# A change to a kernel

A Trainium2 kernel in raw Bass. Each change is traced through the code before it is run; then its result is given, and at the end why.

## The inputs

From the reference program:

~~~python
D_MODEL = 1024
BATCH = 1
SEQ = 512
DEPTH = 1
DEC_BATCH = 8
DEC_SEQ = 8
PAST_LEN = 4096
PAGE_SIZE = 128
POOL_WIDTH = D_MODEL // 2
POOL_WINDOWS = (2, 4, 8, 16)
N_POOL_GROUPS = len(POOL_WINDOWS)
POOL_GROUP = POOL_WIDTH // N_POOL_GROUPS
POOL_HIST = max(POOL_WINDOWS) - 1
N_HEADS = 8
HEAD_DIM = 64
ATTN_WIDTH = N_HEADS * HEAD_DIM
MOBA_BLOCK = 256
MOBA_TOPK = 3
Q_BLOCK = 128
ATTN_SCALE = HEAD_DIM ** -0.5
MIX_IN = POOL_WIDTH + 3 * ATTN_WIDTH
MIX_WIDTH = POOL_WIDTH + ATTN_WIDTH
N_GROUPS = 4
EXPERTS_PER_GROUP = 8
N_EXPERTS = N_GROUPS * EXPERTS_PER_GROUP
EXPERT_TOPK = 2
D_FF_EXPERT = D_MODEL // 2
ROW_BLOCK = 128
EPS = 1e-6
kernel_name = 'hymba_pool_moba_hmoe_step'
_drawn_inputs = setup_inputs
def setup_inputs(seed: int = 0) -> dict:
    key = jax.random.key(seed)
    ks = jax.random.split(key, 32)
    f32 = jnp.float32
    D = D_MODEL
    n_pages = PAST_LEN // PAGE_SIZE
    n_used = DEC_BATCH * n_pages
    n_phys = n_used + max(1, n_used // 4)
    def nrm(k, shape, scale):
        return jax.random.normal(k, shape, f32) * scale
    return {
        'x_prompt': nrm(ks[0], (BATCH, SEQ, D), 1.0),
        'x_sample': nrm(ks[1], (DEC_BATCH, DEC_SEQ, D), 1.0),
        'cache_k': nrm(ks[2], (DEPTH, n_phys, PAGE_SIZE, N_HEADS, HEAD_DIM), 1.0),
        'cache_v': nrm(ks[3], (DEPTH, n_phys, PAGE_SIZE, N_HEADS, HEAD_DIM), 1.0),
        'state_pool': nrm(ks[4], (DEPTH, DEC_BATCH, POOL_HIST, POOL_WIDTH), 1.0),
        'page_table': jax.random.permutation(ks[5], n_phys)[:n_used].reshape(DEC_BATCH, n_pages).astype(jnp.int32),
        'c_prompt': nrm(ks[6], (BATCH, D), 1.0),
        'c_sample': nrm(ks[7], (DEC_BATCH, D), 1.0),
        'w_ada': nrm(ks[8], (DEPTH, D, 6 * D), 0.5 * D ** -0.5),
        'b_ada': nrm(ks[9], (DEPTH, 6 * D), 0.01),
        'g_attn_norm': 1.0 + nrm(ks[10], (DEPTH, D), 0.02),
        'w_in': nrm(ks[11], (DEPTH, D, MIX_IN), D ** -0.5),
        'g_q': 1.0 + nrm(ks[12], (DEPTH, HEAD_DIM), 0.02),
        'g_k': 1.0 + nrm(ks[13], (DEPTH, HEAD_DIM), 0.02),
        'w_pool': nrm(ks[14], (DEPTH, N_POOL_GROUPS, POOL_GROUP, POOL_GROUP), POOL_GROUP ** -0.5),
        'pool_scale': 1.0 + nrm(ks[15], (DEPTH, POOL_WIDTH), 0.02),
        'w_out': nrm(ks[16], (DEPTH, MIX_WIDTH, D), MIX_WIDTH ** -0.5),
        'g_ffn_norm': 1.0 + nrm(ks[17], (DEPTH, D), 0.02),
        'w_group': nrm(ks[18], (DEPTH, D, N_GROUPS), D ** -0.5),
        'b_group': nrm(ks[19], (DEPTH, N_GROUPS), 0.01),
        'w_expert': nrm(ks[20], (DEPTH, D, N_EXPERTS), D ** -0.5),
        'b_expert': nrm(ks[21], (DEPTH, N_EXPERTS), 0.01),
        'w_gate': nrm(ks[22], (DEPTH, N_EXPERTS, D, D_FF_EXPERT), D ** -0.5),
        'w_up': nrm(ks[23], (DEPTH, N_EXPERTS, D, D_FF_EXPERT), D ** -0.5),
        'w_down': nrm(ks[24], (DEPTH, N_EXPERTS, D_FF_EXPERT, D), D_FF_EXPERT ** -0.5),
    }
def setup_inputs(seed=0):
    import zlib
    import numpy as np
    out = dict(_drawn_inputs(seed))
    spreads = {}
    factors = {'cache_v': 3.164,
     'b_ada': 3.716,
     'g_attn_norm': 2.992,
     'g_q': 8.0,
     'g_k': 2.809,
     'pool_scale': 8.0,
     'g_ffn_norm': 5.665,
     'b_group': 8.0,
     'b_expert': 31.433}
    for name, (base, spread) in spreads.items():
        noise = np.random.default_rng([zlib.crc32(name.encode()), seed]).standard_normal(out[name].shape)
        drawn = base * np.exp(spread * noise) if base else spread * noise
        out[name] = jnp.asarray(drawn.astype(out[name].dtype))
    for name, factor in factors.items():
        out[name] = (out[name] * factor).astype(out[name].dtype)
    return out
~~~

## The kernel

This version passes the check below. Parts that the changes do not touch are left out, as marked.

~~~python
import concourse.bass as bass
from concourse import mybir
from contextlib import ExitStack
import numpy as np
D = 1024
NP, NB, NQ = 512, 8, 8
NS = NB * NQ
NT = NP + NS
KT = D // 128
NSEQ = 1 + NB
PW, AW, HD, NH = 512, 512, 64, 8
HIST = 15
PAST, PAGE, BLK, TOPK = 4096, 128, 256, 3
NBLK = PAST // BLK
CH = 512
NCH = PAST // CH
PPC = CH // PAGE
NE, FF = 32, 512
RB = 64
MAXBLK = NE + 2 * NT // RB
NOV = MAXBLK - NE
TT = (NT + 127) // 128
# ... lines 23 to 25 left out
US = HIST + NQ
UW = HIST + NP + NB * US
def const_layout():
    at, out = 0, {}
# ... lines 30 to 36 left out
def build_kernel(nc, d, o):
# ... lines 38 to 41 left out
    with ctx:
# ... lines 43 to 48 left out
        xP = wbuf[:, :].rearrange("p (k t) -> p k t", k=KT)
        uxr = sb("uxr", [128, 4 * UW])
        uX = uxr[:, :].rearrange("p (g t) -> p g t", g=4)
        rstd = uxr[:, 0:NT]
        xS = uxr[:, NT:NT + KT * NS].rearrange("p (k t) -> p k t", k=KT)
        hP, hS = sb("hP", [128, KT, NP]), sb("hS", [128, KT, NS])
        mP, mS = hP, hS
        qP, kP = sb("qP", [128, 4, NP]), sb("kP", [128, 4, NP])
        vP = sb("vP", [128, NP // 128, AW])
        qS, kS = sb("qS", [128, 4, NS]), sb("kS", [128, 4, NS])
        vS = sb("vS", [128, AW])
        modT = sb("modT", [128, 6 * KT, NSEQ])
        big = sb("big", [128, PAST + 128 + 33 * 64])
        L = big[:, 0:PAST + 128]
        PT = big[:, PAST + 128:PAST + 128 + 33 * 64].rearrange("p (t c) -> p t c", c=64)
        unused = [big[:, PAST + 128 + BLK * i:PAST + 128 + BLK * (i + 1)] for i in range(8)]
        sq = big[:, 0:KT * NT].rearrange("p (k t) -> p k t", t=NT)
        CL, CW = const_layout()
        cst = sb("cst", [128, CW])
        C = {n: cst[:, a:a + w] for n, (a, w) in CL.items()}
        ones = sb("ones", [128, 128])
# ... lines 70 to 76 left out
        pscale = gcols[:, 2 * KT + 2:2 * KT + 6]
# ... lines 78 to 81 left out
        st = sb("st", [128, 8])
        nmax, gmax_, negm, tot, rinv = (st[:, i:i + 1] for i in range(5))
# ... lines 84 to 91 stand in the diff
        part2 = big[:, 5 * 1024:5 * 1024 + 512]
        zst = [big[:, i * 512:(i + 1) * 512] for i in range(2)]
        B = [ctx.enter_context(nc.psum_tensor(f"bank{i}", [128, 512], f32)) for i in range(8)]
        h2d = nc.dram_tensor("h2d", (2 * NT, 512), f32, kind="Internal").ap()
        y2 = nc.dram_tensor("y2", (2 * (2 * NT + RB), 512), f32, kind="Internal").ap()
        s = {n: sem(n) for n in (
            "small", "x_in", "late_in", "wpool_in", "zeroed", "silu", "ada_part", "ada_copied", "ada_cols",
            "ada_done", "squared", "sums", "rooted", "h_scaled", "h_ready", "zP", "zS", "zS_copied", "zS_turned", "zP_out", "zS_out",
            "hsq", "hsum", "hroot", "normed", "qbd_ready", "pooled", "ypool", "ypool_out",
# ... lines 101 to 112 stand in the diff
        gathered = [sem(f"gathered{i}") for i in range(2)]
        y_back = [sem(f"y_back{i}") for i in range(TT)]
# ... lines 115 to 123 left out
            def then(ins):
                n[0] += 1
                ins.then_inc(sm, 1)
                eng.wait_ge(sm, start + n[0])
# ... lines 128 to 137 left out
        at = [0]
# ... lines 139 to 143 left out
        lg = cut(TT * 36).rearrange("p (t n) -> p t n", t=TT)
        lg8 = cut(TT * 8).rearrange("p (t n) -> p t n", t=TT)
        gtop = cut(TT * 8).rearrange("p (t n) -> p t n", t=TT)
        etop = cut(TT * 8).rearrange("p (t n) -> p t n", t=TT)
        ein = cut(TT * 8).rearrange("p (t n) -> p t n", t=TT)
# ... lines 149 to 156 left out
        wts = sb("wts", [128, 2, TT])
        ek = cut(TT * 2)
# ... lines 159 to 164 stand in the diff
        prod = ri[:, 576:576 + TT * 2 * 32]
        past = ri[:, 1400:1400 + TT * 2 * 8]
        ti = ri[:, 1024:1024 + 300].bitcast(u32)
        gidx = ti[:, 0:TT * 8].rearrange("p (t n) -> p t n", t=TT)
        eidx = ti[:, 40:40 + TT * 8].rearrange("p (t n) -> p t n", t=TT)
        oveif = cut(NOV)
        npf = cut(2)
        nint = sb("nint", [1, 3 + NOV], i32)
# ... lines 173 to 191 left out
        yc = [ring[:, (2 * TT + i) * 1024:(2 * TT + 1 + i) * 1024] for i in range(2)]
# ... lines 193 to 198 left out
        def _(sp):
# ... lines 200 to 219 left out
            def batch_loads(b, unit):
# ... lines 221 to 236 left out
                for c in range(NCH):
# ... lines 238 to 241 left out
                    for g, pg in enumerate(at_):
                        sp.dma_start(vslot[c][:, g, :], d["v"][ds(pg, 1), :, :].rearrange("a p n -> (a p) n"))\
# ... lines 244 to 251 stand in the diff
            sp.wait_ge(s["k_used"], 4 + NB * NCH)
            for u in range(2):
                sp.dma_start(slot[u], w_out[:, :, u * 512:(u + 1) * 512]).then_inc(s[f"wo_full{u}"], 16)
            sp.wait_ge(s["mixP"], 1 + 4)
            sp.wait_ge(s["p_stored"], 1 + 4)
            sp.dma_start(xP[:, :, :], xT[:, :, 0:NP]).then_inc(s["x_back"], 16)
            sp.dma_start(xS[:, :, :], xT[:, :, NP:NT]).then_inc(s["x_back"], 16)
            sp.dma_start(wrt, d["w_route"].rearrange("(k p) n -> p k n", p=128)).then_inc(s["x_back"], 16)
            sp.dma_start(brt, d["b_route"]).then_inc(s["x_back"], 16)
# ... lines 261 to 268 stand in the diff
            load_expert(0, 0)
            sp.wait_ge(s["mixS"], 8)
# ... lines 271 to 285 stand in the diff
                sp.wait_ge(gathered[p], 16 * n_pair + 16)
            for t in range(TT):
# ... lines 288 to 300 left out
        def _(pool):
# ... lines 302 to 317 left out
            for g in range(4):
                src = uX[:, g, :]
                for a in range(g + 1):
# ... lines 321 to 326 left out
                    src = dst
# ... lines 328 to 330 left out
            with pool.Fori(0, 4) as j:
                pool.wait_ge(s["p_logits"], 8 * j + 1)
                pool.sem_inc(s["settle"], 1)
                for k, (dst, src) in enumerate(((pslope, C["slopes"][:, ds(2 * j, 2)]),
# ... lines 335 to 337 left out
                    if k == 3:
                        pool.wait_ge(s["mixP"], j + 1)
                        pool.sem_inc(s["settle"], 1)
# ... lines 341 to 349 stand in the diff
            for p in range(2):
                gather(p)
# ... lines 352 to 356 left out
                    pool.sem_inc(s["settle"], 1)
# ... lines 358 to 360 left out
                    pool.sem_inc(s["settle"], 1)
                    pool.indirect_dma_start(y2, bass.IndirectOffsetOnAxis(six[p][:, :], 0), Yo[p], None)\
                        .then_inc(y_scat[p], 16)
        def norm_roots(act, sq_s, sum_s, root_s):
            for k in range(KT):
                act.activation(sq[:, k, 0:NP], xP[:, k, :], ACT.Square)
                act.activation(sq[:, k, NP:NT], xS[:, k, :], ACT.Square).then_inc(sq_s, 1)
            act.wait_ge(sum_s, 2)
            act.activation(rstd[:, 0:NP], B[4][:, :], ACT.Sqrt, scale=1.0 / D, bias=C["eps"])
            act.activation(rstd[:, NP:NT], B[5][:, 0:NS], ACT.Sqrt, scale=1.0 / D, bias=C["eps"]).then_inc(root_s, 1)
# ... lines 371 to 375 left out
        def norm_pe(pe, sq_s, sum_s):
            for k in range(KT):
                pe.wait_ge(sq_s, k + 1)
                p_ = pe.matmul(B[4][:, :], ones[:, :], sq[:, k, 0:NP], start=k == 0, stop=k == KT - 1)
                s_ = pe.matmul(B[5][:, 0:NS], ones[:, :], sq[:, k, NP:NT], start=k == 0, stop=k == KT - 1)
            p_.then_inc(sum_s, 1)
            s_.then_inc(sum_s, 1)
        def norm_scale(dve, then, scaled_s, g, scale, shift):
# ... lines 384 to 391 left out
            for k in range(KT):
                dve.scalar_tensor_tensor(hP[:, k, :], xP[:, k, :], coef[:, k, 0:1], rstd[:, 0:NP],
                                         ALU.mult, ALU.mult).then_inc(scaled_s, 1)
        uxs = uX[:, :, HIST + NP:UW].rearrange("p g (b t) -> p g b t", b=NB)
        pieces = [(qS[:, :, :].rearrange("p j t -> p (j t)"), 0), (kS[:, :, :].rearrange("p j t -> p (j t)"), 1)]
        pieces += [(qP[:, m, :], 0) for m in range(4)] + [(kP[:, m, :], 1) for m in range(4)]
        hsq, hrt = ([vP[:, i + a, :] for i in range(2)] for a in (0, 2))
# ... lines 399 to 407 stand in the diff
        scale_of = {points[x + 1]: e for e, x in enumerate(start_at)}
        turn_of = {points[min(x + 3, 15)]: e for e, x in enumerate(start_at)}
# ... lines 410 to 413 left out
        def _(act):
# ... lines 415 to 444 left out
            def act_batch(b, extra):
                act.wait_ge(s["o_sum"], b + 1)
                for c in range(NCH):
# ... lines 448 to 450 left out
                    for n in range(2):
                        ins = act.activation(unused[2 * (c % 4) + n], B[c % 2][:, BLK * n:BLK * (n + 1)], ACT.Copy,
# ... lines 453 to 465 left out
                for g in range(NCH):
                    for n in range(2 * g, 2 * g + 2):
                        act.activation(L[:, BLK * n:BLK * (n + 1)], L[:, BLK * n:BLK * (n + 1)], ACT.Exp,
                                       bias=ebias[:, n:n + 1], accum_out=esum[:, n:n + 1]).then_inc(s["probs"], 1)
# ... lines 470 to 485 left out
                act.sem_inc(s["settle"], 1)
# ... lines 487 to 490 left out
            for b in range(4):
                def tiles_out(kind, c):
                    if b >= 2 and kind == "q" and c < 6:
                        if c == 0:
                            act.wait_ge(s["pooled"], 4)
                            act.wait_ge(s["zP_out"], 4 * b)
                        if c >= 2:
# ... lines 498 to 509 stand in the diff
                    act.wait_ge(s["zS_out"], 4)
                    act.wait_ge(s["late_in"], 4 * 16)
                    act.dma_start(o["poolT"].rearrange("(g p) b t -> p g b t", p=128)[:, :, 0, :],
                                  uX[:, :, NP:NP + HIST]).then_inc(s["stored"], 16)
# ... lines 514 to 524 stand in the diff
            act.dma_start(o["v"][0:NP, :].rearrange("(r p) n -> p r n", p=128), vP[:, :, :]).then_inc(s["stored"], 16)
            with act.Fori(4, NB) as b:
                def prompt_step(kind, c):
# ... lines 528 to 535 left out
                    if (kind, c) in exp_of:
# ... lines 537 to 539 left out
                        act.activation(plog[h][:, 0:128 * (i + 1)], plog[h][:, 0:128 * (i + 1)], ACT.Exp,
                                       bias=pst[:, h:h + 1], accum_out=pst[:, 2 + h:3 + h]).then_inc(s["p_exp"], 1)
                    if kind == "e":
                        act.wait_ge(s["mixP"], b - 4 + 2)
                        act.sem_inc(s["settle"], 1)
# ... lines 545 to 553 stand in the diff
                act.activation(h2tok[0:r, t // 2, 512 * (t % 2):512 * (t % 2) + 512], B[t % 2][0:r, :], ACT.Copy)\
                    .then_inc(s["h2_out"], 1)
            for t in range(TT):
                r = min(128, NT - 128 * t)
                act.wait_ge(s["h2_out"], 2 * t + 2)
                act.dma_start(h2d[256 * t:256 * t + 2 * r, :].rearrange("(p h) n -> p (h n)", h=2),
                              h2tok[0:r, t, :]).then_inc(s["h2_stored"], 16)
            act.wait_ge(s["g_exp_in"], 1)
# ... lines 562 to 568 stand in the diff
                    act.wait_ge(s["x_turned"], 2 * i + p + 1)
                    act.activation(XT[p], B[0][:, :], ACT.Copy).then_inc(s["xT_ready"], 1)
                    act.wait_ge(s["gate_up"], 2 * i + p + 1)
                    act.activation(gs[p], B[1][:, 0:256], ACT.Silu).then_inc(s["silu_ready"], 1)
                    act.wait_ge(s["a_turned"], 2 * i + p + 1)
# ... lines 574 to 582 left out
        def _(dve):
# ... lines 584 to 648 left out
                dve.sem_inc(s["settle"], 1)
                then2(dve.max(top8[:, :], gsum[:, :]))
                dve.sem_inc(s["settle"], 1)
# ... lines 652 to 667 left out
                dve.tensor_reduce(tot, esum[:, :], AX.X, ALU.add).then_inc(s["dve3"], 1)
# ... lines 669 to 673 left out
            def pooling(g):
                w = 2 << g
                src = (win1, win2)[g % 2]
# ... lines 677 to 695 left out
            with dve.Fori(4, NB) as b:
                def prompt_step(kind, c):
# ... lines 698 to 706 left out
                    if (kind, c) in score_of:
# ... lines 708 to 713 left out
                        dve.scalar_tensor_tensor(plog[h][:, 0:w], C["causal"][:, NP - w:NP], pslope[:, h:h + 1], B[5][:, 0:w],
                                                 ALU.mult, ALU.add).then_inc(s["p_logits"], 1)
                        dve.wait_ge(s["p_logits"], n + e + 2)
# ... lines 717 to 722 stand in the diff
                    .then_inc(s["res1"], 1)
                dve.wait_ge(s["mixS"], m + 1)
                if m:
                    dve.wait_ge(s["res1"], 2 * m)
                then(dve.tensor_tensor(part[:, 0:NS].rearrange("p (b q) -> p b q", b=NB),
# ... lines 728 to 746 stand in the diff
            then(dve.tensor_tensor(goh, C["iota"][:, 0:4].unsqueeze(1).to_broadcast([128, TT, 4]),
                                   gif.unsqueeze(2).to_broadcast([128, TT, 4]), ALU.is_equal))
            g4 = gtmp.rearrange("p (t g e) -> p t g e", t=TT, g=4)
            then(dve.tensor_tensor(g4, lg[:, :, 4:36].rearrange("p t (g e) -> p t g e", g=4),
# ... lines 751 to 758 stand in the diff
            then(dve.scalar_tensor_tensor(ek2, gif.unsqueeze(2).to_broadcast([128, TT, 2]), 8.0, ek2, ALU.mult, ALU.add))
            hotv = hot.rearrange("p (x e) -> p x e", e=32)
            then(dve.tensor_tensor(hotv, C["iota"][:, 0:NE].unsqueeze(1).to_broadcast([128, 2 * TT, 32]),
                                   ek.unsqueeze(2).to_broadcast([128, 2 * TT, 32]), ALU.is_equal))
# ... lines 763 to 768 stand in the diff
            dve.wait_ge(s["g_exp"], 2)
            then(dve.scalar_tensor_tensor(eden, eex, 1.0, gw, ALU.add, ALU.mult))
            then(dve.reciprocal(wts[:, 0, :], eden))
            then(dve.tensor_tensor(wts[:, 1, :], wts[:, 0, :], eex, ALU.mult))
            dve.wait_ge(s["ranked"], 1)
# ... lines 774 to 803 left out
            then(dve.tensor_scalar(ovt[0:1, 0:NOV // 2], C["two"][0:1, 0:NOV // 2], incl[0:1, 31:32], None, ALU.is_lt))
            then(dve.tensor_reduce(npf[0:1, 1:2], ovt[0:1, 0:NOV // 2], AX.X, ALU.add))
# ... lines 806 to 811 stand in the diff
                                   blk_.unsqueeze(2).to_broadcast([128, 2 * TT, MAXBLK]), ALU.is_equal))
            b0 = blks[:, :, 0, :].rearrange("p (t k) b -> p t k b", k=2)
            then(dve.tensor_tensor(b0, b0, C["valid"].unsqueeze(2).unsqueeze(3).to_broadcast([128, TT, 2, MAXBLK]), ALU.mult))
            pay = C["payload"].rearrange("p (x c) -> p x c", c=2)
            for c in range(2):
# ... lines 817 to 822 stand in the diff
            free = ovt[:, 0:MAXBLK]
            then(dve.tensor_scalar(free, ls[:, 0, :], -1.0, 1.0, ALU.mult, ALU.add))
# ... lines 825 to 832 stand in the diff
                for p in range(2):
                    dve.wait_ge(gathered[p], 16 * i + 16)
                    dve.tensor_scalar(gix[p][:, :], tblS[:, 0, ds(2 * i + (2 + p), 1)], 0, None, ALU.add).then_inc(s["g_staged"], 1)
                    dve.wait_ge(y_scat[p], 16 * i + 16)
                    dve.tensor_scalar(six[p][:, :], tblS[:, 1, ds(2 * i + p, 1)], 0, None, ALU.add).then_inc(s["s_staged"], 1)
                    dve.wait_ge(s["silu_ready"], 2 * i + p + 1)
# ... lines 839 to 870 stand in the diff
            pe.sem_inc(s["turned"], 1)
            pe.sem_inc(s["turned_out"], 1)
            pe.sem_inc(s["newT"], 1)
            pe.sem_inc(s["o_sum"], 1)
            pe.sem_inc(s["o_scaled"], 1)
            pe.sem_inc(s["oT_out"], 1)
            pe.sem_inc(s["mixP"], 1)
# ... lines 878 to 924 left out
            def pe_batch(b, extra):
# ... lines 926 to 970 left out
                pe.transpose(B[2][:, 256:384], On, C["ident"]).then_inc(s["oT"], 1)
            pe.wait_ge(s["h_ready"], KT)
            for b in range(4):
                def tiles(kind, c):
                    if b >= 2 and kind == "q" and 2 <= c < 6:
# ... lines 976 to 981 stand in the diff
                            if b:
                                pe.wait_ge(s["zP_out"], 4 * b)
                        if m == 3:
                            pe.wait_ge(s["zP_out"], 4 * b + 1)
                        for k in range(KT):
# ... lines 987 to 989 left out
                            else:
                                last = pe.matmul(zbank[m][:, :], hP[:, k, 128 * m:128 * m + 128], w2[:, k, :],
# ... lines 992 to 1006 stand in the diff
                    n = 8 * (b - 4)
                    if (kind, c) in turn_of:
# ... lines 1009 to 1035 left out
            for m in range(KT):
                if m % 4 == 0:
                    pe.wait_ge(s[f"wo_full{m // 4}"], 16)
                if m >= 2:
                    pe.wait_ge(s["res1"], 2 * (m - 1))
                for k in range(KT):
                    w = slot[m // 4][:, k, 128 * (m % 4):128 * (m % 4) + 128]
                    a = pe.matmul(B[m % 2][:, :], w, mP[:, k, :], start=k == 0, stop=k == KT - 1)
# ... lines 1044 to 1059 stand in the diff
                if t >= 2:
                    pe.wait_ge(s["h2_out"], t - 1)
                for k in range(4):
# ... lines 1063 to 1082 stand in the diff
                    for c in range(4):
                        last = pe.transpose(B[0][:, 128 * c:128 * c + 128], Xg[p][:, 128 * c:128 * c + 128], C["ident"])
                    last.then_inc(s["x_turned"], 1)
                    xv = XT[p].rearrange("q (c h r) -> q c h r", c=4, h=2)
                    pe.wait_ge(s["xT_ready"], 2 * i + p + 1)
                    for w in range(2):
                        pe.wait_ge(e_full[p][w], 16 * i + 16)
                        wv = eslot[p][w].rearrange("q (k n) -> q k n", k=KT)
                        for k in range(KT):
                            h, c = divmod(k, 4)
# ... lines 1093 to 1098 stand in the diff
                        last = pe.transpose(B[3][:, 128 * c:128 * c + 128], aa[p][:, 128 * c:128 * c + 128], C["ident"])
                    last.then_inc(s["a_turned"], 1)
# ... lines 1101 to 1109 left out
                                             start=k == 0, stop=k == FF // 128 - 1)
                    last.then_inc(s["down"], 1)
# ... lines 1112 to 1122 stand in the diff
    lay, width = const_layout()
    c = np.zeros((128, width), np.float32)
    def put(name, a):
        at, w = lay[name]
# ... lines 1127 to 1148 left out
    tok = 128 * np.arange(TT)[None] + p[:, None]
# ... lines 1150 to 1154 left out
    put("two", np.tile(2 * np.arange(16), (128, 1)))
# ... lines 1156 to 1159 left out
def kernel(**inputs):
# ... lines 1161 to 1165 left out
    cc = _np.ascontiguousarray
# ... lines 1167 to 1171 left out
    arr = {
        "xT": cc(x.T), "cT": cc(c9.T), "consts": constants(), "pages": a["page_table"].reshape(1, -1),
        "b_ada": cc(_np.broadcast_to(cols(a["b_ada"][0])[:, :, None], (128, 6 * KT, NSEQ))),
        "gcols": cc(_np.concatenate([cols(a["g_attn_norm"][0]), cols(a["g_ffn_norm"][0]), gq, gk, cols(a["pool_scale"][0])], 1)),
        "w_ada": a["w_ada"][0], "w_in": a["w_in"][0], "w_out": a["w_out"][0], "w_pool": a["w_pool"][0],
# ... lines 1177 to 1183 stand in the diff
    outs = {"yT": (D, NT), "kT": (AW, NT), "v": (NT, AW), "poolT": (PW, NSEQ, HIST)}
    nc = _bacc.Bacc("TRN2", target_bir_lowering=False, num_devices=1)
# ... lines 1186 to 1194 left out
~~~

## The check

Each version is built for the chip and then run in the instruction-level simulator with its race detector on. The run must end, and the outputs must be finite and agree with the reference within bounds. A version can fail by a data race, a semaphore race, a deadlock, NaN or inf, wrong values, a read of memory that it has not written, or a refusal by the build. The simulator fills memory that was never written with NaN and refuses most reads of bytes that still belong to an earlier tile.

## Change 1, to the kernel above

~~~diff
--- before.py
+++ after.py
@@ -84,8 +84,9 @@
         esum = sb("esum", [128, NBLK + 1])
         On = part[:, 0:128]
         qst = part[:, 128:256].rearrange("p (j c) -> p j c", j=4)
-        wrt = uxr[:, 1536:1536 + KT * 36].rearrange("p (k n) -> p k n", k=KT)
+        wrt = uxr[:, 1536:1536 + KT * 64].rearrange("p (k n) -> p k n", k=KT)
         brt = uxr[:, 2048:2084]
+        zr = uxr[:, 2176:2176 + NT]
         bT = ring[:, 5 * U:5 * U + 6 * KT * NSEQ].rearrange("p (c s) -> p c s", s=NSEQ)
         wpool = hP[:, 4, :].rearrange("p (g n) -> p g n", g=4)
         win1, win2 = (vP[:, :, :].rearrange("p a b -> p (a b)")[:, i * UW:(i + 1) * UW] for i in range(2))
@@ -101,12 +102,11 @@
             "q_staged", "new_scored", "new_out", "k_used", "s_out", "g_summed", "exp_bias", "probs", "turned", "turned_out",
             "newT", "newT_out", "v_used", "o_sum", "rinv_ready", "o_scaled", "oT", "oT_out", "w2_full", "x_back",
             "staged", "p_scores", "p_logits", "p_neg", "p_exp", "p_prob", "p_turned", "p_turned_out", "p_out", "p_stored",
-            "wo_full0", "wo_full1", "mixP", "mixS", "res1", "squared2", "sums2", "rooted2", "h_scaled2", "h2_ready", "h2_turn",
-            "h2_out", "h2_stored", "route_scores", "g_exp_in", "g_exp", "hot", "ranked", "listed", "lists_summed",
-            "n_ready",
-            "g_staged", "s_staged", "x_turned", "xT_ready", "gate_up", "silu_ready", "act_ready", "a_turned",
+            "wo_full0", "wo_full1", "mixP", "mixS", "res1", "squared2", "sq_summed", "sums2", "rooted2", "h_scaled2", "h2_ready", "h2_turn",
+            "h2_out", "h2_stored", "route_parts", "route_copied", "route_scores", "g_exp_in", "g_exp", "hot", "ranked", "listed", "lists_summed",
+            "g_staged", "s_staged", "x_turned", "xT_ready", "gate_done", "gate_up", "count_ready", "silu_ready", "act_ready", "a_turned",
             "aT_ready", "down", "y_out", "w_given", "weighted", "combined", "c_turned", "final", "stored",
-            "dve", "dve2", "dve3", "act", "pool", "pool2", "settle", "bank_cleared")}
+            "dve", "dve2", "dve3", "act", "pool", "pool2", "settle")}
         w_full = [sem(f"w_full{i}") for i in range(4)]
         k_full = [sem(f"k_full{i}") for i in range(4)]
         v_full = [sem(f"v_full{i}") for i in range(8)]
@@ -159,6 +159,7 @@
         hot = cut(TT * 2 * 32)
         hotm = cut(TT * 32).rearrange("p (t e) -> p t e", t=TT)
         cum = cut((TT + 1) * 32).rearrange("p (t e) -> p t e", t=TT + 1)
+        cnt = vP[:, 3, 256:256 + (TT + 1) * 32].rearrange("p (t e) -> p t e", t=TT + 1)
         over, incl, base2 = cut(32), cut(32), cut(32)
         pos, ost, bno, far, blk_ = (cut(TT * 2) for _ in range(5))
         ovt = ri[:, 0:NOV * 32]
@@ -244,8 +245,6 @@
                             .then_inc(v_full[c], 16)
             for b in range(4):
                 batch_loads(b, b)
-            sp.wait_ge(s["zP"], 16)
-            sp.dma_start(wpool, d["w_pool"].rearrange("g p n -> p g n")).then_inc(s["wpool_in"], 16)
             with sp.Fori(4, NB) as b:
                 batch_loads(b, None)
             w_out = d["w_out"].rearrange("(k p) n -> p k n", p=128)
@@ -261,8 +260,10 @@
             wg = d["w_gate"].rearrange("e (k p) n -> e p k n", p=128)
             wu = d["w_up"].rearrange("e (k p) n -> e p k n", p=128)
             wd = d["w_down"].rearrange("e (k p) n -> e p k n", p=128)
-            def load_expert(e, p):
+            def load_expert(e, p, blk=None):
                 for i, (w, k) in enumerate(((wg, KT), (wu, KT), (wd, FF // 128))):
+                    if blk is not None:
+                        sp.wait_ge(s[("gate_done", "gate_up", "down")[i]], blk + 1)
                     sp.dma_start(eslot[p][i].rearrange("q (k n) -> q k n", k=k),
                                  w[ds(e, 1), :, :, :].rearrange("a q k n -> (a q) k n")).then_inc(e_full[p][i], 16)
             sp.wait_ge(s["v_used"], 8 + NB * NCH)
@@ -271,15 +272,13 @@
             load_expert(1, 1)
             with sp.Fori(1, NE // 2 - 1) as i:
                 for p in range(2):
-                    sp.wait_ge(s["down"], 2 * i + p - 1)
-                    load_expert(2 * i + p, p)
-            sp.wait_ge(s["n_ready"], 1)
+                    load_expert(2 * i + p, p, 2 * i + p - 2)
+            sp.wait_ge(s["count_ready"], 1)
             n_pair = sp.value_load(nint[0:1, 0:1], min_val=NE // 2, max_val=MAXBLK // 2)
             with sp.Fori(0, n_pair - (NE // 2 - 1)) as i:
                 for p in range(2):
                     e = sp.value_load(nint[0:1, ds(1 + 2 * i + p, 1)], min_val=0, max_val=NE - 1)
-                    sp.wait_ge(s["down"], 2 * i + (NE + p - 3))
-                    load_expert(e, p)
+                    load_expert(e, p, 2 * i + (NE + p - 4))
             for p in range(2):
                 sp.wait_ge(y_scat[p], 16 * n_pair + 16)
             for p in range(2):
@@ -341,9 +340,9 @@
                     pool.tensor_copy(dst, src).then_inc(s["staged"], 1)
                     pool.wait_ge(s["staged"], 4 * j + k + 1)
                     pool.sem_inc(s["settle"], 1)
-            pool.wait_ge(s["n_ready"], 1)
+            pool.wait_ge(s["count_ready"], 1)
+            n_pair = pool.value_load(nint[0:1, 0:1], min_val=NE // 2, max_val=MAXBLK // 2)
             pool.wait_ge(s["h2_stored"], 16 * TT)
-            n_pair = pool.value_load(nint[0:1, 0:1], min_val=NE // 2, max_val=MAXBLK // 2)
             def gather(p):
                 pool.indirect_dma_start(Xg[p], None, h2d, bass.IndirectOffsetOnAxis(gix[p][:, :], 0)).then_inc(gathered[p], 16)
             pool.wait_ge(s["g_staged"], 2)
@@ -399,9 +398,9 @@
         pool_at = {("q", 2): 0, ("q", 6): 1, ("v", 0): 2, ("v", 4): 3}
         steps = [(h, i) for i in range(4) for h in range(2)]
         zbank = [B[5], B[6], B[7], B[5]]
-        z_at = {("q", 1): (0,), ("q", 3): (1,), ("q", 5): (2,), ("q", 7): (3,)}
-        z_out_at = [{("q", 2): (0,), ("q", 4): (1,), ("q", 6): (2,), ("s", 0): (3,)}] * 3
-        z_out_at += [{("q", 6): (0, 1), ("q", 7): (2,), ("s", 0): (3,)}]
+        z_at = {("q", 3): (0,), ("q", 5): (1,), ("q", 6): (2,), ("q", 7): (3,)}
+        z_out_at = [{("q", 4): (0,), ("q", 6): (1,), ("q", 7): (2,), ("s", 0): (3,)}] * 3
+        z_out_at += [{("q", 6): (0,), ("q", 7): (1, 2), ("s", 0): (3,)}]
         points = [("q", c) for c in range(NCH)] + [("v", c) for c in range(NCH)]
         start_at = [0, 1, 3, 5, 7, 9, 11, 13]
         score_of = {points[x]: e for e, x in enumerate(start_at)}
@@ -498,12 +497,20 @@
                             head_root(4 * (b - 2) + c)
                         if c < 4:
                             head_square(4 * (b - 2) + c + 2)
+                    if b == 3 and kind == "v" and 3 <= c < 7:
+                        g = c - 3
+                        act.wait_ge(s["ypool"], g + 1)
+                        act.activation(mP[:, g, :], B[5 + g % 2][:, :], ACT.Copy, scale=pscale[:, g:g + 1])
+                        act.activation(mS[:, g, :], B[7 - 4 * (g % 2)][:, 0:NS], ACT.Copy, scale=pscale[:, g:g + 1])\
+                            .then_inc(s["ypool_out"], 1)
                     for m in z_out_at[b].get((kind, c), ()):
                         act.wait_ge(s["zP"], 4 * b + m + 1)
                         if b == 3 and m == 0:
                             act.wait_ge(s["normed"], 10)
                         dst = (uX[:, m, HIST:HIST + NP], qP[:, m, :], kP[:, m, :], vP[:, m, :])[b]
                         act.activation(dst, zbank[m][:, :], ACT.Copy).then_inc(s["zP_out"], 1)
+                        if b == 3 and m == 3:
+                            act.dma_start(wpool, d["w_pool"].rearrange("g p n -> p g n")).then_inc(s["wpool_in"], 16)
                 act_batch(b, tiles_out)
                 if b == 0:
                     act.wait_ge(s["zP_out"], 4)
@@ -514,11 +521,6 @@
                     for g in range(4):
                         act.dma_start(o["poolT"][g * 128:(g + 1) * 128, 1:NSEQ, :], uxs[:, g, :, NQ:US])\
                             .then_inc(s["stored"], 16)
-            for g in range(4):
-                act.wait_ge(s["ypool"], g + 1)
-                act.activation(mP[:, g, :], B[5 + g % 2][:, :], ACT.Copy, scale=pscale[:, g:g + 1])
-                act.activation(mS[:, g, :], B[g % 2][:, 0:NS], ACT.Copy, scale=pscale[:, g:g + 1])\
-                    .then_inc(s["ypool_out"], 1)
             act.wait_ge(s["zP_out"], 16)
             act.wait_ge(s["normed"], 10)
             act.dma_start(o["kT"].rearrange("(j p) t -> p j t", p=128)[:, :, 0:NP], kP[:, :, :]).then_inc(s["stored"], 16)
@@ -545,9 +547,17 @@
                         act.activation(mP[:, ds(b, 1), :].rearrange("p a t -> p (a t)"), B[7][:, :], ACT.Copy)\
                             .then_inc(s["p_stored"], 1)
                 act_batch(b, prompt_step)
-            act.wait_ge(s["res1"], 2 * KT)
-            norm_roots(act, s["squared2"], s["sums2"], s["rooted2"])
+            for k in range(KT):
+                act.wait_ge(s["res1"], 2 * k + 2)
+                act.activation(sq[:, k, 0:NP], xP[:, k, :], ACT.Square)
+                act.activation(sq[:, k, NP:NT], xS[:, k, :], ACT.Square).then_inc(s["squared2"], 1)
+            act.wait_ge(s["sums2"], 1)
+            act.activation(rstd[:, 0:NP], B[4][:, :], ACT.Sqrt, scale=1.0 / D, bias=C["eps"])
+            act.activation(rstd[:, NP:NT], B[5][:, 0:NS], ACT.Sqrt, scale=1.0 / D, bias=C["eps"]).then_inc(s["rooted2"], 1)
             norm_shift(act, s["h_scaled2"], s["h2_ready"], 3)
+            act.wait_ge(s["route_parts"], 1)
+            act.activation(zr[:, 0:NP], B[6][:, :], ACT.Copy)
+            act.activation(zr[:, NP:NT], B[7][:, 0:NS], ACT.Copy).then_inc(s["route_copied"], 1)
             for t in range(2 * TT):
                 r = min(128, NT - 128 * (t // 2))
                 act.wait_ge(s["h2_turn"], t + 1)
@@ -562,7 +572,7 @@
             act.activation(gexp, gexp, ACT.Exp).then_inc(s["g_exp"], 1)
             act.wait_ge(s["g_exp_in"], 2)
             act.activation(eex, edif, ACT.Exp).then_inc(s["g_exp"], 1)
-            act.wait_ge(s["n_ready"], 1)
+            act.wait_ge(s["count_ready"], 1)
             n_pair = act.value_load(nint[0:1, 0:1], min_val=NE // 2, max_val=MAXBLK // 2)
             with act.Fori(0, n_pair) as i:
                 for p in range(2):
@@ -717,6 +727,10 @@
                         dve.tensor_reduce(pst[:, h:h + 1], plog[h][:, 0:w], AX.X, ALU.max, negate=True).then_inc(s["p_neg"], 1)
                 dve_batch(b, prompt_step)
             dve.wait_ge(s["x_back"], 64)
+            def sum_squares(k):
+                dve.wait_ge(s["squared2"], k + 1)
+                dve.wait_ge(s["sq_summed"], k)
+                dve.tensor_tensor(sq[:, 0, :], sq[:, 0, :], sq[:, k, :], ALU.add).then_inc(s["sq_summed"], 1)
             for m in range(KT):
                 dve.wait_ge(s["mixP"], 5 + m + 1)
                 dve.scalar_tensor_tensor(xP[:, m, :], B[m % 2][:, :], modT[:, 2 * KT + m, 0:1], xP[:, m, :], ALU.mult, ALU.add)\
@@ -728,19 +742,27 @@
                                        B[2 + m % 2][:, 0:NS].rearrange("p (b q) -> p b q", b=NB),
                                        modT[:, 2 * KT + m, 1:NSEQ].unsqueeze(2).to_broadcast([128, NB, NQ]), ALU.mult))
                 dve.tensor_tensor(xS[:, m, :], xS[:, m, :], part[:, 0:NS], ALU.add).then_inc(s["res1"], 1)
-            dve.memset(B[6][:, :], 0.0).then_inc(s["bank_cleared"], 1)
+                if m >= 2:
+                    sum_squares(m - 1)
+            sum_squares(KT - 1)
             dve.wait_ge(s["rooted2"], 1)
             then(dve.reciprocal(rstd, rstd))
             norm_scale(dve, then, s["h_scaled2"], g2, 4, 3)
             dve.wait_ge(s["stored"], 9 * 16)
             then(dve.memset(lg8, OFF))
+            then(dve.memset(lg, 0.0))
+            then(dve.memset(cnt, 0.0))
             dve.wait_ge(s["route_scores"], 1)
-            then(dve.tensor_tensor(lg, B[6][:, 0:TT * 36].rearrange("p (t n) -> p t n", t=TT),
-                                   brt[:, :].unsqueeze(1).to_broadcast([128, TT, 36]), ALU.add))
+            dve.tensor_tensor(lg[:, 0:TT - 1, :], B[4][:, 0:(TT - 1) * 36].rearrange("p (t n) -> p t n", n=36),
+                              brt[:, :].unsqueeze(1).to_broadcast([128, TT - 1, 36]), ALU.add)
+            then(dve.tensor_tensor(lg[0:NS, TT - 1, :], B[4][0:NS, (TT - 1) * 36:TT * 36], brt[0:NS, :], ALU.add))
             then(dve.tensor_copy(lg8[:, :, 0:4], lg[:, :, 0:4]))
             for t in range(TT):
-                then(dve.max(gtop[:, t, :], lg8[:, t, :]))
-                then(dve.max_index(gidx[:, t, :], gtop[:, t, :], lg8[:, t, :]))
+                ins = dve.max(gtop[:, t, :], lg8[:, t, :])
+            then(ins)
+            for t in range(TT):
+                ins = dve.max_index(gidx[:, t, :], gtop[:, t, :], lg8[:, t, :])
+            then(ins)
             then(dve.tensor_copy(gif, gidx[:, :, 0]))
             dve.tensor_tensor(gexp, lg[:, :, 0:4], gtop[:, :, 0:1].to_broadcast([128, TT, 4]), ALU.subtract)\
                 .then_inc(s["g_exp_in"], 1)
@@ -751,8 +773,11 @@
                                    goh.unsqueeze(3).to_broadcast([128, TT, 4, 8]), ALU.mult))
             then(dve.tensor_reduce(ein, g4.rearrange("p t g e -> p t e g"), AX.X, ALU.add))
             for t in range(TT):
-                then(dve.max(etop[:, t, :], ein[:, t, :]))
-                then(dve.max_index(eidx[:, t, :], etop[:, t, :], ein[:, t, :]))
+                ins = dve.max(etop[:, t, :], ein[:, t, :])
+            then(ins)
+            for t in range(TT):
+                ins = dve.max_index(eidx[:, t, :], etop[:, t, :], ein[:, t, :])
+            then(ins)
             dve.tensor_tensor(edif, etop[:, :, 1], etop[:, :, 0], ALU.subtract).then_inc(s["g_exp_in"], 1)
             ek2 = ek.rearrange("p (t k) -> p t k", k=2)
             then(dve.tensor_copy(ek2, eidx[:, :, 0:2]))
@@ -763,6 +788,8 @@
             h4 = hot.rearrange("p (t k e) -> p t k e", t=TT, k=2)
             then(dve.tensor_tensor(hotm, h4[:, :, 0, :], h4[:, :, 1, :], ALU.add))
             then(dve.tensor_tensor(hotm, hotm, C["valid"].unsqueeze(2).to_broadcast([128, TT, 32]), ALU.mult))
+            for t in range(TT):
+                then(dve.tensor_tensor(cnt[:, t + 1, :], cnt[:, t, :], hotm[:, t, :], ALU.add))
             dve.sem_inc(s["hot"], 1)
             dve.wait_ge(s["g_exp"], 1)
             then(dve.tensor_reduce(gw, gexp, AX.X, ALU.add))
@@ -806,6 +833,7 @@
             then(dve.tensor_scalar(nint[0:1, 0:1], npf[0:1, 1:2], float(NE // 2), None, ALU.add))
             then(dve.tensor_copy(nint[0:1, 1:3], C["iota"][0:1, NE - 2:NE]))
             then(dve.tensor_copy(nint[0:1, 3:3 + NOV], oveif[0:1, :]))
+            dve.sem_inc(s["count_ready"], 1)
             then(dve.tensor_tensor(rows, C["iota"].unsqueeze(1).unsqueeze(1).to_broadcast([128, 2 * TT, 2, RB]),
                                    pos.unsqueeze(2).unsqueeze(2).to_broadcast([128, 2 * TT, 2, RB]), ALU.is_equal))
             then(dve.tensor_tensor(blks[:, :, 0, :], C["iota"][:, 0:MAXBLK].unsqueeze(1).to_broadcast([128, 2 * TT, MAXBLK]),
@@ -817,6 +845,7 @@
                 ins = dve.tensor_tensor(blks[:, :, 1 + c, :], blks[:, :, 0, :],
                                         pay[:, :, c:c + 1].to_broadcast([128, 2 * TT, MAXBLK]), ALU.mult)
                 ins.then_inc(s["listed"], 1)
+            n_pair = dve.value_load(nint[0:1, 0:1], min_val=NE // 2, max_val=MAXBLK // 2)
             dve.wait_ge(s["lists_summed"], 1)
             dve.wait_ge(s["zeroed"], 4)
             ls = B[5][:, 0:3 * MAXBLK].rearrange("p (c b) -> p c b", c=3)
@@ -825,8 +854,6 @@
             then(dve.scalar_tensor_tensor(free, free, C["dump"], ls[:, 2, :], ALU.mult, ALU.add))
             then(dve.tensor_scalar(tblS[:, 0, 0:MAXBLK], ls[:, 1, :], C["half"], None, ALU.add))
             then(dve.tensor_scalar(tblS[:, 1, 0:MAXBLK], free, C["half"], None, ALU.add))
-            dve.sem_inc(s["n_ready"], 1)
-            n_pair = dve.value_load(nint[0:1, 0:1], min_val=NE // 2, max_val=MAXBLK // 2)
             for p in range(2):
                 dve.tensor_copy(gix[p][:, :], tblS[:, 0, p:p + 1]).then_inc(s["g_staged"], 1)
             with dve.Fori(0, n_pair) as i:
@@ -839,32 +866,37 @@
                     dve.tensor_tensor(aa[p], gs[p], B[2][:, 0:256], ALU.mult).then_inc(s["act_ready"], 1)
                     dve.wait_ge(s["down"], 2 * i + p + 1)
                     dve.tensor_copy(Yo[p], B[4 + p][:, :]).then_inc(s["y_out"], 1)
-            for t in range(TT):
+            def combine(t):
                 r = min(128, NT - 128 * t)
                 dve.wait_ge(y_back[t], 32)
                 dve.wait_ge(s["weighted"], t + 1)
                 dve.scalar_tensor_tensor(yc[t % 2][0:r, :], yb[t][1][0:r, :], wts[0:r, 1, t:t + 1], yc[t % 2][0:r, :],
                                          ALU.mult, ALU.add).then_inc(s["combined"], 1)
-                for k in range(KT):
-                    if k % 4 == 0:
-                        dve.wait_ge(s["c_turned"], 2 * t + k // 4 + 1)
-                    src = B[k // 4][:, (k % 4) * 128:(k % 4) * 128 + r]
+            combine(0)
+            for t in range(TT):
+                if t < TT - 1:
+                    combine(t + 1)
+                for f in range(2):
+                    dve.wait_ge(s["c_turned"], 2 * t + f + 1)
+                    bank = B[2 * (t % 2) + f]
                     if t < TT - 1:
-                        x = xP[:, k, 128 * t:128 * t + 128]
-                        dve.scalar_tensor_tensor(x, src, modT[:, 5 * KT + k, 0:1], x, ALU.mult, ALU.add)\
-                            .then_inc(s["final"], 1)
-                    elif k % 4 == 3:
+                        for k in range(4 * f, 4 * f + 4):
+                            x = xP[:, k, 128 * t:128 * t + 128]
+                            dve.scalar_tensor_tensor(x, bank[:, (k % 4) * 128:(k % 4) * 128 + 128], modT[:, 5 * KT + k, 0:1], x,
+                                                     ALU.mult, ALU.add).then_inc(s["final"], 1)
+                    else:
+                        if f:
+                            dve.wait_ge(s["final"], KT * t + f)
                         add = part[:, 0:4 * NS].rearrange("p (k b q) -> p k b q", k=4, b=NB)
                         then(dve.tensor_tensor(
-                            add, B[k // 4][:, :].rearrange("p (k t) -> p k t", k=4)[:, :, 0:NS]
-                            .rearrange("p k (b q) -> p k b q", b=NB),
-                            modT[:, 5 * KT + k - 3:5 * KT + k + 1, 1:NSEQ].unsqueeze(3).to_broadcast([128, 4, NB, NQ]), ALU.mult))
-                        dve.tensor_tensor(xS[:, k - 3:k + 1, :], xS[:, k - 3:k + 1, :],
+                            add, bank[:, :].rearrange("p (k t) -> p k t", k=4)[:, :, 0:NS].rearrange("p k (b q) -> p k b q", b=NB),
+                            modT[:, 5 * KT + 4 * f:5 * KT + 4 * f + 4, 1:NSEQ].unsqueeze(3).to_broadcast([128, 4, NB, NQ]), ALU.mult))
+                        dve.tensor_tensor(xS[:, 4 * f:4 * f + 4, :], xS[:, 4 * f:4 * f + 4, :],
                                           part[:, 0:4 * NS].rearrange("p (k t) -> p k t", k=4), ALU.add).then_inc(s["final"], 1)
-                        dve.wait_ge(s["final"], t * KT + k // 4 + 1)
         @block.tensor
         def _(pe):
             pe.sem_inc(s["ada_part"], 4)
+            pe.sem_inc(s["sq_summed"], 1)
             pe.sem_inc(s["ada_done"], 2)
             pe.sem_inc(s["s_out"], 2)
             pe.sem_inc(s["g_summed"], 2)
@@ -976,6 +1008,17 @@
                         if c == 2:
                             pe.wait_ge(s["new_out"], b + 1)
                         head_sum(4 * (b - 2) + c)
+                    if b == 3 and kind == "v" and 2 <= c < 6:
+                        g = c - 2
+                        if g == 0:
+                            pe.wait_ge(s["pooled"], 4)
+                            pe.wait_ge(s["zP_out"], 16)
+                            pe.wait_ge(s["wpool_in"], 16)
+                        if g >= 2:
+                            pe.wait_ge(s["ypool_out"], g - 1)
+                        pe.matmul(B[5 + g % 2][:, :], wpool[:, g, :], uX[:, g, HIST:HIST + NP], start=True, stop=True)
+                        pe.matmul(B[7 - 4 * (g % 2)][:, 0:NS], wpool[:, g, :], uxs[:, g, :, HIST:US], start=True, stop=True)\
+                            .then_inc(s["ypool"], 1)
                     for m in z_at.get((kind, c), ()):
                         if m == 0:
                             pe.wait_ge(s["w2_full"], 16 * (b + 1))
@@ -992,15 +1035,6 @@
                                                  start=k == 0, stop=k == KT - 1)
                         last.then_inc(s["zP"], 1)
                 pe_batch(b, tiles)
-            pe.wait_ge(s["pooled"], 4)
-            pe.wait_ge(s["zP_out"], 16)
-            pe.wait_ge(s["wpool_in"], 16)
-            for g in range(4):
-                if g >= 2:
-                    pe.wait_ge(s["ypool_out"], g - 1)
-                pe.matmul(B[5 + g % 2][:, :], wpool[:, g, :], uX[:, g, HIST:HIST + NP], start=True, stop=True)
-                pe.matmul(B[g % 2][:, 0:NS], wpool[:, g, :], uxs[:, g, :, HIST:US], start=True, stop=True)\
-                    .then_inc(s["ypool"], 1)
             pe.wait_ge(s["ypool_out"], 4)
             with pe.Fori(4, NB) as b:
                 def prompt_step(kind, c):
@@ -1044,16 +1078,24 @@
                     b_ = pe.matmul(B[2 + m % 2][:, 0:NS], w, mS[:, k, :], start=k == 0, stop=k == KT - 1)
                 a.then_inc(s["mixP"], 1)
                 b_.then_inc(s["mixS"], 1)
-            norm_pe(pe, s["squared2"], s["sums2"])
-            pe.wait_ge(s["h2_ready"], KT)
-            pe.wait_ge(s["h_scaled2"], 1)
-            pe.wait_ge(s["bank_cleared"], 1)
+            pe.wait_ge(s["sq_summed"], KT)
+            pe.matmul(B[4][:, :], ones[:, :], sq[:, 0, 0:NP], start=True, stop=True)
+            pe.matmul(B[5][:, 0:NS], ones[:, :], sq[:, 0, NP:NT], start=True, stop=True).then_inc(s["sums2"], 1)
             def tok(k, t):
                 return hP[:, k, 128 * t:128 * t + 128] if t < 4 else hS[:, k, :]
+            pe.wait_ge(s["h_scaled2"], 1)
+            for k in range(KT):
+                pe.wait_ge(s["h2_ready"], k + 1)
+                h = k % 2
+                pe.matmul(B[6][64 * h:64 * h + 64, :], wrt[:, k, :], hP[:, k, :], start=k < 2, stop=k >= KT - 2)
+                last = pe.matmul(B[7][64 * h:64 * h + 64, 0:NS], wrt[:, k, :], hS[:, k, :], start=k < 2, stop=k >= KT - 2)
+            last.then_inc(s["route_parts"], 1)
+            pe.wait_ge(s["route_copied"], 1)
             for t in range(TT):
                 r = min(128, NT - 128 * t)
-                for k in range(KT):
-                    last = pe.matmul(B[6][0:r, 36 * t:36 * t + 36], tok(k, t), wrt[:, k, :], start=k == 0, stop=k == KT - 1)
+                for h in range(2):
+                    last = pe.matmul(B[4][0:r, 36 * t:36 * t + 36], zr[64 * h:64 * h + 64, 128 * t:128 * t + r],
+                                     C["ident"][64 * h:64 * h + 64, 64 * h:64 * h + 36], start=h == 0, stop=h == 1)
             last.then_inc(s["route_scores"], 1)
             for t in range(2 * TT):
                 r = min(128, NT - 128 * (t // 2))
@@ -1063,20 +1105,16 @@
                     last = pe.transpose(B[t % 2][0:r, 128 * k:128 * k + 128], tok(4 * (t % 2) + k, t // 2), C["ident"])
                 last.then_inc(s["h2_turn"], 1)
             pe.wait_ge(s["hot"], 1)
-            for t in range(TT):
-                for a in range(t + 1):
-                    pe.matmul(B[7][:, 32 * t:32 * t + 32], C["before"] if a == t else ones[:, :], hotm[:, a, :],
-                              start=a == 0, stop=a == t)
-            for a in range(TT):
-                last = pe.matmul(B[7][:, 32 * TT:32 * TT + 32], ones[:, :], hotm[:, a, :], start=a == 0, stop=a == TT - 1)
-            last.then_inc(s["ranked"], 1)
+            pe.matmul(B[7][:, 0:32 * TT], ones[:, :], cnt[:, 0:TT, :].rearrange("p t e -> p (t e)"), start=True, stop=False)
+            pe.matmul(B[7][:, 0:32 * TT], C["before"], hotm.rearrange("p t e -> p (t e)"), start=False, stop=True)
+            pe.matmul(B[7][:, 32 * TT:32 * TT + 32], ones[:, :], cnt[:, TT, :], start=True, stop=True).then_inc(s["ranked"], 1)
+            pe.wait_ge(s["count_ready"], 1)
+            n_pair = pe.value_load(nint[0:1, 0:1], min_val=NE // 2, max_val=MAXBLK // 2)
             pe.wait_ge(s["listed"], 2)
             for x in range(2 * TT):
                 last = pe.matmul(B[5][:, 0:3 * MAXBLK], rows[:, x, :, :].rearrange("p h r -> p (h r)"),
                                  blks[:, x, :, :].rearrange("p c b -> p (c b)"), start=x == 0, stop=x == 2 * TT - 1)
             last.then_inc(s["lists_summed"], 1)
-            pe.wait_ge(s["n_ready"], 1)
-            n_pair = pe.value_load(nint[0:1, 0:1], min_val=NE // 2, max_val=MAXBLK // 2)
             with pe.Fori(0, n_pair) as i:
                 for p in range(2):
                     pe.wait_ge(gathered[p], 16 * i + 16)
@@ -1093,6 +1131,8 @@
                             for f in range(2):
                                 last = pe.matmul(B[1 + w][64 * f:64 * f + 64, 0:256], xv[:, c, h, :],
                                                  wv[:, k, 256 * f:256 * f + 256], start=k == 0, stop=k == KT - 1)
+                        if w == 0:
+                            last.then_inc(s["gate_done"], 1)
                     last.then_inc(s["gate_up"], 1)
                     pe.wait_ge(s["act_ready"], 2 * i + p + 1)
                     for c in range(2):
@@ -1112,11 +1152,11 @@
             for t in range(TT):
                 r = min(128, NT - 128 * t)
                 pe.wait_ge(s["combined"], t + 1)
-                if t:
-                    pe.wait_ge(s["final"], KT * t)
+                if t >= 2:
+                    pe.wait_ge(s["final"], KT * (t - 1))
                 for k in range(KT):
-                    last = pe.transpose(B[k // 4][:, 128 * (k % 4):128 * (k % 4) + r], yc[t % 2][0:r, 128 * k:128 * k + 128],
-                                        C["ident"][0:r, 0:r])
+                    last = pe.transpose(B[2 * (t % 2) + k // 4][:, 128 * (k % 4):128 * (k % 4) + r],
+                                        yc[t % 2][0:r, 128 * k:128 * k + 128], C["ident"][0:r, 0:r])
                     if k % 4 == 3:
                         last.then_inc(s["c_turned"], 1)
 def constants():
@@ -1177,7 +1217,7 @@
         "histT": cc(a["state_pool"][0].transpose(2, 0, 1)),
         "kT": cc(a["cache_k"][0].reshape(nph, PAGE, 4, 128).transpose(0, 3, 2, 1)),
         "v": a["cache_v"][0].reshape(nph, PAGE, AW),
-        "w_route": cc(_np.concatenate([a["w_group"][0], a["w_expert"][0]], 1)),
+        "w_route": cc(_np.concatenate([a["w_group"][0], a["w_expert"][0], _np.zeros((D, 28), _np.float32)], 1)),
         "b_route": cc(_np.broadcast_to(_np.concatenate([a["b_group"][0], a["b_expert"][0]])[None], (128, 36))),
         "w_gate": a["w_gate"][0], "w_up": a["w_up"][0], "w_down": a["w_down"][0],
     }
~~~

### Trace

1. The diff, in its order.
   - `wrt` grows to 8*64 columns of `uxr`. `zr` is new at `uxr` 2176, and `cnt` is new in `vP[:, 3, 256:448]`.
   - Semaphores: `n_ready` and `bank_cleared` go. `sq_summed`, `route_parts`, `route_copied`, `gate_done` and `count_ready` come.
   - SP: the `wpool` load moves to Activation, and `load_expert` waits piece by piece.
   - `z_at` and `z_out_at` shift. The pooled projection moves into batch 3, on banks 5/6 and 7/3.
   - The second norm sums squares on Vector. Routing runs on banks 6/7, then `zr`, then bank 4.
   - max and max_index are batched. Counting goes through `cnt`. The final combine alternates bank pairs.
   - `w_route` is padded to 64 columns.

2. `uxr` layout. US=23 and UW=15+512+184=711, so the width is 2844. `xS` is 576..1088, `wrt` 1536..2048, `brt` 2048..2084 and `zr` 2176..2752. These are disjoint and inside the tensor. The host gives 4+32+28=64 route columns, which matches the DMA rearrangement.

3. Does the `zr` write meet the poolT stores that read `uX`? Group 3 starts at 2133, so its stores read 2645..2844, which overlaps `zr`. The older `xS` load already overlaps group 0's 576..711, and `brt` overlaps group 2's 1934..2133. SP issues those loads after `mixP` and `p_stored`. The wait on `stored` that would order them is in left-out lines. `zr` is written much later, behind the same chain (`x_back` to `res1` to `h2_ready`), but the printed lines do not prove it for group 3.

4. z tiles. In batches 0..2 tile 0 is made at q3 and copied at q4. Tile 1 goes q5 to q6, tile 2 q6 to q7, and tile 3 q7 to s0. Tile 3 reuses bank 5 after `wait_ge(s["zP_out"], 4 * b + 1)`, which the copy of tile 0 at q4 meets. In batch 3 tile 0 is copied at q6 after `normed` 10. The last head sum, 4+5=9, is at q5, before it. Tensor at q7 needs 13 and Activation reaches it at q6 without needing q7, so no cycle shows.

5. `wpool` into `hP[:, 4, :]`. Activation issues it after `wait_ge(s["zP"], 16)`, so every prompt z matmul has read `hP`. Tensor waits `wpool_in` 16 at v2. `mP = hP` groups 0..3 are written at v3..v6, also after those reads.

6. Pooled projection. Tensor v2..v5 writes g=0..3 to banks 5, 6, 5, 6 and 7, 3, 7, 3. Before g=0 it waits `zP_out` 16, so banks 5, 6 and 7 have been copied out. For g=2 it waits `ypool_out` 1, given at Activation v3; g=3 waits 2, given at v4. `pooled` 4 is already awaited by Activation at batch 2, q0, so it cannot stall on batch 3. Who else holds bank 3 in the v phase? `pe_batch` is left out, so that stays open. Prompt steps start only after `ypool_out` 4.

7. Square sums. Tensor increments `sq_summed` once at its start. `sum_squares(1)` waits 1, k=4 waits 4, k=7 waits 7 and ends at 8, and Tensor waits KT=8. Each also waits `squared2` k+1. Activation waits `res1` 2k+2, which Vector gives at m=k. `sum_squares(m-1)` at m=2 needs `res1` 4, given after m=1, so the order has no cycle. Activation's first write into `sq` follows `mixP` 6, after the attention's uses of `big` on Tensor.

8. Route matmuls. For k even the output is partitions 0..63, for k odd 64..127. `start=k < 2` clears the bits of each pair of quadrants once, and the Trainium skill's PSUM page makes the clear per bank and quadrant. So neither half clears the other. `h_scaled2` 1 is the same wait that covered `hS` before, and `h2_ready` k+1 covers `hP[:, k]`. Activation copies banks 6 and 7 after `route_parts`, and Tensor later writes bank 7 after `route_copied`.

9. Folding the halves. The stationary operand is `zr[64h:64h+64, ...]` with identity block `[64h:64h+64, 64h:64h+36]`, so both halves add columns 0..35. The value is right. Bank 4's norm reads precede `route_copied` on Activation. Is the pair a bank conflict? h=0 and h=1 sit in different row tiles and write one bank with no wait. The PSUM page of the Trainium skill warns that two row tiles in one bank × quadrant can collide. Both are on one queue, where matmuls start and complete in program order. Whether the race detector reports this pair is not settled by the code. It remains a real risk.

10. `lg` rows 64..127 of the last tile used to come from the cleared bank. Now `memset(lg, 0.0)` fills them, and the adds write four full tiles and `0:NS` of the fifth. Bank 4 is read only where it was written. The batched max loops end in `then(ins)`. Vector is strict FIFO, so the last completion covers the five.

11. Counting. `cnt` is cleared after `stored` 9*16, so the v store has read it. `cnt[t+1]=cnt[t]+hotm[t]`; ones × `cnt[0:5]` plus before × `hotm` equals the old double loop. The second matmul has start False over the same 160 columns, whose bits the first set. The third starts on columns 160..191 after that group has finished, so its clear does no harm.

12. `count_ready` comes after the last `nint` write and its `then`. The tables are ready later, but the Pool gather still waits `g_staged` 2, and the first Tensor block waits `gathered`. Tensor writes bank 5 in the loop only after `act_ready`, past Vector's read of the lists.

13. Expert loads. For i=1, p=0, blk=0 and the waits are `gate_done`, `gate_up` and `down` ≥1. In the overflow loop i=0, p=0 gives blk 28, so 29, equal to the old NE+p-3=29. Each slot piece is freed by the matmuls that read it.

14. Combine. `combine(0)`, then `combine(t+1)` before the finals of t. Tensor at t=2 waits `final` 8, freeing banks 0/1; t=4 waits 24, the finals of tiles 0..2. The last tile uses 32, and f=1 waits 33 before reusing `part`. Activation's `weighted` waits are left out; the natural release of `yc` for `combine(t+1)`, `c_turned`, is met without the finals of t.

15. No certain failure was found. The riskiest accesses are the two row tiles in bank 4, ordered only by Tensor's program order, and bank 3 in batch 3, whose other users are left out. The waits `zP_out` 16 and `route_copied` close other bank reuses. The forecast is a pass, with a bank conflict as the main alternative.

Verdict before the run: it passes the check (chance of passing: 66 in 100).

### Result

The version failed with a data race.

~~~text
PsumBankConflict: PSUM bank conflict (core 0): PE WRITE(bank4) and the earlier PE WRITE(bank4) both use PSUM bank 4, partitions 0-31, and nothing orders them: the earlier instruction is PE instruction #2253 and engine PE is only synchronized with PE instructions through #2252. PSUM collision: two Tensor Engine matmuls from different row tiles (stationary operands at SBUF partitions 0 and 64, tiling mode 64x128) write the same PSUM bank quadrant (partitions 0-127 and 0-127) without ordering. The PE array runs different row tiles of one tiling mode concurrently; on trn2 this is NRT error 1004 (PSUM_COLLISION) at 4 or more fp32 columns per matmul and silently wrong sums at 1-2 columns.
Prior Instruction I-6698 :  PE Matmult wait:S[route_copied]>=1 out=[dt.float32@bank4_set:[[512, 128], [1, 36]]] in=[dt.float32@cst_set:[[1903, 64], [1, 36]], dt.float32@uxr_set+2176:[[2844, 64], [1, 128]]] start_tensor_calc=True stop_tensor_calc=False tile_size=(64, 128) tile_position=(0, 0) 
Current Instruction I-6699 :  PE Matmult out=[dt.float32@bank4_set:[[512, 128], [1, 36]]] in=[dt.float32@cst_set+121856:[[1903, 64], [1, 36]], dt.float32@uxr_set+184192:[[2844, 64], [1, 128]]] start_tensor_calc=False stop_tensor_calc=True tile_size=(64, 128) tile_position=(64, 0) 
~~~

## Trying a fix

Step 9 found it: I-6698 and I-6699 are its h=0 and h=1 matmuls, tile positions (0, 0) and (64, 0), both into bank 4; `route_copied` orders neither against the other. Taking all 128 partitions of `zr` in each matmul leaves one row tile and needs no wait.

~~~diff
--- before.py
+++ after.py
@@ -1095,6 +1095,6 @@
                 r = min(128, NT - 128 * t)
                 for h in range(2):
-                    last = pe.matmul(B[4][0:r, 36 * t:36 * t + 36], zr[64 * h:64 * h + 64, 128 * t:128 * t + r],
-                                     C["ident"][64 * h:64 * h + 64, 64 * h:64 * h + 36], start=h == 0, stop=h == 1)
+                    last = pe.matmul(B[4][0:r, 36 * t:36 * t + 36], zr[:, 128 * t:128 * t + r],
+                                     C["ident"][:, 64 * h:64 * h + 36], start=h == 0, stop=h == 1)
             last.then_inc(s["route_scores"], 1)
             for t in range(2 * TT):
~~~

Both matmuls of a token tile now contract 128 partitions, so no pair of row tiles remains in bank 4. Identity columns 0..35 and 64..99 pick the two halves and the accumulation adds them. All of `zr` is written, and its padding rows are finite because the host pads with zeros. No memory or count is added. What remains is a later fault hidden so far: counting, early `count_ready`, piecewise expert loads, or the combine's alternating banks beside left-out waits. Chance of passing: 84 in 100.

The patched version passed the check.

The run confirms the cause and the forecast: with all 128 partitions of `zr` in both matmuls the check passes, though the patched version was not run on a chip. The patch cures the fault by removing the second row tile, and it adds no wait. It gives up the half-height contraction of the fold and keeps two matmuls per `t`. The later faults that the forecast feared did not show.

## Why change 1 failed

The deciding rule is on the Trainium skill's PSUM page: different row tiles may not access one bank at the same time, and software must order them. Queue order is therefore not enough for this pair. A chip would be harmed, since 36 fp32 columns lie above the 4 at which the page measured the error. Before the change each route matmul into `B[6]` took the full height, so its writes shared one row tile.

The trace in hindsight. Step 9 found the exact pair and the PSUM page's warning, then wrote "Both are on one queue, where matmuls start and complete in program order" and left the matter open. It set a general order for matmuls against the specific exception for row tiles. The printed code already gave the rest: starts 0 and 64, the same bank and columns, and no `wait_ge` in the inner loop. The conflict was therefore certain in the first trip, `t` = 0. Step 15 then wrote "No certain failure was found", and the forecast was a pass.

Step 8 reads its case rightly: those matmuls take 128 stationary partitions and split the output at partitions 0 and 64, so they are column tiles in different quadrants. The counts in steps 7, 13 and 14 agree with the code. The patched version leaves the bank 3 code that step 6 left open untouched, and it passed in the simulator.

To carry over. When a change splits a contraction across partition halves and accumulates both into one PSUM region, compare the start partitions of the stationary operands: different row tiles need a wait or an explicit drain between them, or a change such as full-height matmuls that leaves one row tile, since the shared queue is not enough.
